# Opening phase of the hybrid layer: input load order, number of k-tiles multiplied before the norm is known, and the hand-written PE order

A Trainium2 kernel in Tile, reviewed for correctness before it was run.

## The reference

~~~python
import math
import jax, jax.numpy as jnp
from jax import lax
import numpy as np
D_MODEL = 1024
BATCH = 1
SEQ = 512
DEPTH = 1
GRID_W = 64
CTX_LEN = 256
EPS = 1e-6
N_MOD = 6
SSD_EXPAND = 2
D_SSD = SSD_EXPAND * D_MODEL
SSD_HEADDIM = 64
SSD_HEADS = D_SSD // SSD_HEADDIM
SSD_GROUPS = 4
SSD_HPG = SSD_HEADS // SSD_GROUPS
SSD_STATE = 128
SSD_CONV = 3
SSD_CHUNK = 128
D_BC = SSD_GROUPS * SSD_STATE
D_XBC = D_SSD + 2 * D_BC
DT_MIN = 1e-3
DT_MAX = 1e-1
ATT_HEADS = 16
ATT_KV_HEADS = 4
ATT_GROUP = ATT_HEADS // ATT_KV_HEADS
ATT_HEADDIM = 64
WINDOW = 128
ATT_BLOCK = 128
D_Q = ATT_HEADS * ATT_HEADDIM
D_KV = ATT_KV_HEADS * ATT_HEADDIM
ROPE_BASE = 10000.0
D_FF = 2816
FFN_CONV = 3
N_BRANCH = 2
Z0 = 0
XBC0 = Z0 + D_SSD
DT0 = XBC0 + D_XBC
Q0 = DT0 + 2 * SSD_HEADS
K0 = Q0 + D_Q
V0 = K0 + D_KV
G0 = V0 + D_KV
D_IN = G0 + N_BRANCH * D_MODEL
kernel_name = 'hybrid_ssd_swa_convffn_dit_block'
def rmsnorm(x, g):
    x32 = x.astype(jnp.float32)
    y = x32 * lax.rsqrt(jnp.mean(x32 * x32, axis=-1, keepdims=True) + EPS)
    return (y * g.astype(jnp.float32)).astype(x.dtype)
def modulate(x, g, shift, scale):
    return rmsnorm(x, g) * (1 + scale) + shift
def dwconv_centred(x, w, b):
    K, C = w.shape
    y = lax.conv_general_dilated(x, w[:, None, :].astype(x.dtype), window_strides=(1,),
                                 padding=[(K // 2, K // 2)],
                                 dimension_numbers=('NWC', 'WIO', 'NWC'),
                                 feature_group_count=C)
    return y + b.astype(x.dtype)
def segsum(a):
    T = a.shape[-1]
    cs = jnp.cumsum(a, axis=-1)
    diff = cs[..., :, None] - cs[..., None, :]
    return jnp.where(jnp.tril(jnp.ones((T, T), dtype=bool)), diff, -jnp.inf)
def ssd_scan(xs, la, bm, cm, h0, with_output):
    f32 = jnp.float32
    Bsz, L, G, R, P = xs.shape
    N = bm.shape[-1]
    T = SSD_CHUNK
    nc = L // T
    xc = xs.astype(f32).reshape(Bsz, nc, T, G, R, P)
    bc = bm.astype(f32).reshape(Bsz, nc, T, G, N)
    cc = cm.astype(f32).reshape(Bsz, nc, T, G, N)
    ac = la.astype(f32).reshape(Bsz, nc, T, G, R).transpose(0, 3, 4, 1, 2)
    cs = jnp.cumsum(ac, axis=-1)
    decay_to_end = jnp.exp(cs[..., -1:] - cs)
    states = jnp.einsum('bcsgn,bgrcs,bcsgrp->bcgrpn', bc, decay_to_end, xc)
    if h0 is None:
        h0 = jnp.zeros((Bsz, G, R, P, N), f32)
    states = jnp.concatenate([h0[:, None].astype(f32), states], axis=1)
    chunk_decay = jnp.exp(segsum(jnp.pad(cs[..., -1], ((0, 0), (0, 0), (0, 0), (1, 0)))))
    states = jnp.einsum('bgrzc,bcgrpn->bzgrpn', chunk_decay, states)
    final = states[:, -1]
    if not with_output:
        return None, final
    cb = jnp.einsum('bclgn,bcsgn->bgcls', cc, bc)
    scores = cb[:, :, None] * jnp.exp(segsum(ac))
    y_diag = jnp.einsum('bgrcls,bcsgrp->bclgrp', scores, xc)
    y_off = jnp.einsum('bclgn,bcgrpn,bgrcl->bclgrp', cc, states[:, :-1], jnp.exp(cs))
    return (y_diag + y_off).reshape(Bsz, L, G, R, P).astype(xs.dtype), final
def ssd_prepare(xbc_raw, dt_raw, conv_w, conv_b, dt_bias, a_log):
    xbc = jax.nn.silu(dwconv_centred(xbc_raw, conv_w, conv_b))
    Bsz, L, _ = xbc.shape
    xs = xbc[..., :D_SSD].reshape(Bsz, L, SSD_GROUPS, SSD_HPG, SSD_HEADDIM)
    bm = xbc[..., D_SSD:D_SSD + D_BC].reshape(Bsz, L, SSD_GROUPS, SSD_STATE)
    cm = xbc[..., D_SSD + D_BC:].reshape(Bsz, L, SSD_GROUPS, SSD_STATE)
    dt = jax.nn.softplus(dt_raw.astype(jnp.float32).reshape(Bsz, L, 2, SSD_HEADS)
                         + dt_bias.astype(jnp.float32))
    la = dt * (-jnp.exp(a_log.astype(jnp.float32)))
    dt = dt.reshape(Bsz, L, 2, SSD_GROUPS, SSD_HPG)
    la = la.reshape(Bsz, L, 2, SSD_GROUPS, SSD_HPG)
    return xs, bm, cm, dt, la
def ssd_bidir(xs, bm, cm, dt, la, h0f, h0b, with_output):
    xf = xs * dt[:, :, 0, :, :, None].astype(xs.dtype)
    xb = xs * dt[:, :, 1, :, :, None].astype(xs.dtype)
    yf, hf = ssd_scan(xf, la[:, :, 0], bm, cm, h0f, with_output)
    yb, hb = ssd_scan(jnp.flip(xb, axis=1), jnp.flip(la[:, :, 1], axis=1), jnp.flip(bm, axis=1),
                      jnp.flip(cm, axis=1), h0b, with_output)
    y = yf + jnp.flip(yb, axis=1) if with_output else None
    return y, hf, hb
def ssd_output(y, xs, z, d_skip, g):
    Bsz, L = y.shape[:2]
    y = y + d_skip.reshape(SSD_GROUPS, SSD_HPG, 1).astype(y.dtype) * xs
    return rmsnorm(y.reshape(Bsz, L, D_SSD) * jax.nn.silu(z), g)
def axial_rope(t, row, col):
    half = ATT_HEADDIM // 2
    inv = ROPE_BASE ** (-jnp.arange(0, half, 2, dtype=jnp.float32) / half)
    def rot(u, pos):
        ang = pos.astype(jnp.float32)[:, None] * inv[None]
        cos = jnp.cos(ang)[None, :, None, :].astype(u.dtype)
        sin = jnp.sin(ang)[None, :, None, :].astype(u.dtype)
        u1, u2 = u[..., :half // 2], u[..., half // 2:]
        return jnp.concatenate([u1 * cos - u2 * sin, u2 * cos + u1 * sin], axis=-1)
    return jnp.concatenate([rot(t[..., :half], row), rot(t[..., half:], col)], axis=-1)
def window_ctx_attention(q, k, v, kc, vc, sink):
    Bsz, L, H, Dh = q.shape
    nb = L // ATT_BLOCK
    scale = Dh ** -0.5
    qb = q.reshape(Bsz, nb, ATT_BLOCK, ATT_KV_HEADS, ATT_GROUP, Dh)
    def band(t):
        tb = t.reshape(Bsz, nb, ATT_BLOCK, ATT_KV_HEADS, Dh)
        tp = jnp.pad(tb, ((0, 0), (1, 1), (0, 0), (0, 0), (0, 0)))
        return jnp.concatenate([tp[:, :-2], tp[:, 1:-1], tp[:, 2:]], axis=2)
    kb, vb = band(k), band(v)
    s_win = jnp.einsum('bnqkgd,bnjkd->bnkgqj', qb, kb) * scale
    s_ctx = jnp.einsum('bnqkgd,bckd->bnkgqc', qb, kc) * scale
    qpos = jnp.arange(nb)[:, None] * ATT_BLOCK + jnp.arange(ATT_BLOCK)[None]
    kpos = (jnp.arange(nb)[:, None] - 1) * ATT_BLOCK + jnp.arange(3 * ATT_BLOCK)[None]
    valid = ((jnp.abs(qpos[:, :, None] - kpos[:, None, :]) <= WINDOW)
             & (kpos >= 0)[:, None, :] & (kpos < L)[:, None, :])
    s_win = jnp.where(valid[None, :, None, None], s_win, -jnp.inf)
    s_sink = jnp.broadcast_to(sink.reshape(1, 1, ATT_KV_HEADS, ATT_GROUP, 1, 1).astype(s_win.dtype),
                              s_win.shape[:-1] + (1,))
    logits = jnp.concatenate([s_win, s_ctx, s_sink], axis=-1).astype(jnp.float32)
    p = jax.nn.softmax(logits, axis=-1).astype(v.dtype)
    nw = 3 * ATT_BLOCK
    Lc = kc.shape[1]
    o = (jnp.einsum('bnkgqj,bnjkd->bnqkgd', p[..., :nw], vb)
         + jnp.einsum('bnkgqc,bckd->bnqkgd', p[..., nw:nw + Lc], vc))
    return o.reshape(Bsz, L, H * Dh)
def ctx_self_attention(q, k, v, sink):
    Bsz, Lc, H, Dh = q.shape
    qg = q.reshape(Bsz, Lc, ATT_KV_HEADS, ATT_GROUP, Dh)
    s = jnp.einsum('bqkgd,bckd->bkgqc', qg, k) * (Dh ** -0.5)
    s_sink = jnp.broadcast_to(sink.reshape(1, ATT_KV_HEADS, ATT_GROUP, 1, 1).astype(s.dtype),
                              s.shape[:-1] + (1,))
    p = jax.nn.softmax(jnp.concatenate([s, s_sink], axis=-1).astype(jnp.float32), axis=-1)
    o = jnp.einsum('bkgqc,bckd->bqkgd', p[..., :Lc].astype(v.dtype), v)
    return o.reshape(Bsz, Lc, H * Dh)
def merge_branches(p, y_ssd, y_att, w_o_ssd, w_o_att, w_out):
    gates = jax.nn.sigmoid(p[..., G0:D_IN])
    g_ssd, g_att = gates[..., :D_MODEL], gates[..., D_MODEL:]
    return (g_ssd * (y_ssd @ w_o_ssd) + g_att * (y_att @ w_o_att)) @ w_out
def token_mixer(h_lat, h_ctx, row, col, w_in, conv_w, conv_b, dt_bias, a_log, d_skip, ssd_g,
                w_o_ssd, w_o_att, sink, w_out, with_ctx_out):
    Bsz, L, _ = h_lat.shape
    Lc = h_ctx.shape[1]
    p_lat = h_lat @ w_in
    p_ctx = h_ctx @ w_in
    xs_c, bm_c, cm_c, dt_c, la_c = ssd_prepare(p_ctx[..., XBC0:DT0], p_ctx[..., DT0:Q0],
                                               conv_w, conv_b, dt_bias, a_log)
    y_c, hf_c, hb_c = ssd_bidir(xs_c, bm_c, cm_c, dt_c, la_c, None, None, with_ctx_out)
    xs_l, bm_l, cm_l, dt_l, la_l = ssd_prepare(p_lat[..., XBC0:DT0], p_lat[..., DT0:Q0],
                                               conv_w, conv_b, dt_bias, a_log)
    y_l, _, _ = ssd_bidir(xs_l, bm_l, cm_l, dt_l, la_l, hf_c, hb_c, True)
    ssd_lat = ssd_output(y_l, xs_l, p_lat[..., Z0:XBC0], d_skip, ssd_g)
    q_l = axial_rope(p_lat[..., Q0:K0].reshape(Bsz, L, ATT_HEADS, ATT_HEADDIM), row, col)
    k_l = axial_rope(p_lat[..., K0:V0].reshape(Bsz, L, ATT_KV_HEADS, ATT_HEADDIM), row, col)
    v_l = p_lat[..., V0:G0].reshape(Bsz, L, ATT_KV_HEADS, ATT_HEADDIM)
    k_c = p_ctx[..., K0:V0].reshape(Bsz, Lc, ATT_KV_HEADS, ATT_HEADDIM)
    v_c = p_ctx[..., V0:G0].reshape(Bsz, Lc, ATT_KV_HEADS, ATT_HEADDIM)
    att_lat = window_ctx_attention(q_l, k_l, v_l, k_c, v_c, sink)
    out_lat = merge_branches(p_lat, ssd_lat, att_lat, w_o_ssd, w_o_att, w_out)
    if not with_ctx_out:
        return out_lat, None
    ssd_ctx = ssd_output(y_c, xs_c, p_ctx[..., Z0:XBC0], d_skip, ssd_g)
    q_c = p_ctx[..., Q0:K0].reshape(Bsz, Lc, ATT_HEADS, ATT_HEADDIM)
    att_ctx = ctx_self_attention(q_c, k_c, v_c, sink)
    out_ctx = merge_branches(p_ctx, ssd_ctx, att_ctx, w_o_ssd, w_o_att, w_out)
    return out_lat, out_ctx
def conv_ffn(h, w_up, conv_w, conv_b, w_down):
    u = dwconv_centred(h @ w_up, conv_w, conv_b)
    a, b = u[..., :D_FF], u[..., D_FF:]
    return (jax.nn.silu(a) * b) @ w_down
def setup_inputs(seed: int = 0) -> dict:
    key = jax.random.key(seed)
    ks = jax.random.split(key, 24)
    f32 = jnp.float32
    def nrm(k, shape, scale):
        return jax.random.normal(k, shape, f32) * scale
    dt0 = jnp.exp(jax.random.uniform(ks[10], (DEPTH, 2, SSD_HEADS), f32,
                                     math.log(DT_MIN), math.log(DT_MAX)))
    return {
        'x': nrm(ks[0], (BATCH, SEQ, D_MODEL), 1.0),
        'c': nrm(ks[1], (BATCH, D_MODEL), 1.0),
        'ctx': nrm(ks[2], (BATCH, CTX_LEN, D_MODEL), 1.0),
        'c_ctx': nrm(ks[3], (D_MODEL,), 1.0),
        'w_mod': nrm(ks[4], (DEPTH, D_MODEL, N_MOD * D_MODEL), 0.5 * D_MODEL ** -0.5),
        'b_mod': nrm(ks[5], (DEPTH, N_MOD * D_MODEL), 0.01),
        'norm1_g': 1.0 + nrm(ks[6], (DEPTH, D_MODEL), 0.05),
        'norm2_g': 1.0 + nrm(ks[7], (DEPTH, D_MODEL), 0.05),
        'w_in': nrm(ks[8], (DEPTH, D_MODEL, D_IN), D_MODEL ** -0.5),
        'ssd_conv_w': nrm(ks[9], (DEPTH, SSD_CONV, D_XBC), SSD_CONV ** -0.5),
        'ssd_conv_b': nrm(ks[11], (DEPTH, D_XBC), 0.01),
        'ssd_dt_bias': dt0 + jnp.log(-jnp.expm1(-dt0)),
        'ssd_a_log': jnp.log(jax.random.uniform(ks[12], (DEPTH, 2, SSD_HEADS), f32, 1.0, 16.0)),
        'ssd_d': 1.0 + nrm(ks[13], (DEPTH, SSD_HEADS), 0.1),
        'ssd_norm_g': 1.0 + nrm(ks[14], (DEPTH, D_SSD), 0.05),
        'w_o_ssd': nrm(ks[15], (DEPTH, D_SSD, D_MODEL), D_SSD ** -0.5),
        'w_o_att': nrm(ks[16], (DEPTH, D_Q, D_MODEL), D_Q ** -0.5),
        'att_sink': nrm(ks[17], (DEPTH, ATT_HEADS), 0.5),
        'w_out': nrm(ks[18], (DEPTH, D_MODEL, D_MODEL), D_MODEL ** -0.5),
        'w_up': nrm(ks[19], (DEPTH, D_MODEL, 2 * D_FF), D_MODEL ** -0.5),
        'ffn_conv_w': nrm(ks[20], (DEPTH, FFN_CONV, 2 * D_FF), FFN_CONV ** -0.5),
        'ffn_conv_b': nrm(ks[21], (DEPTH, 2 * D_FF), 0.01),
        'w_down': nrm(ks[22], (DEPTH, D_FF, D_MODEL), D_FF ** -0.5),
        'final_g': 1.0 + nrm(ks[23], (D_MODEL,), 0.05),
    }
def reference(x, c, ctx, c_ctx, w_mod, b_mod, norm1_g, norm2_g, w_in, ssd_conv_w, ssd_conv_b,
              ssd_dt_bias, ssd_a_log, ssd_d, ssd_norm_g, w_o_ssd, w_o_att, att_sink, w_out,
              w_up, ffn_conv_w, ffn_conv_b, w_down, final_g):
    L = x.shape[1]
    ROWS = L // GRID_W
    row = jnp.broadcast_to(jnp.arange(ROWS)[:, None], (ROWS, GRID_W)).reshape(-1)
    col = jnp.broadcast_to(jnp.arange(GRID_W)[None, :], (ROWS, GRID_W)).reshape(-1)
    for l in range(DEPTH):
        last = l == DEPTH - 1
        mod = jax.nn.silu(c) @ w_mod[l] + b_mod[l]
        sh1, sc1, gt1, sh2, sc2, gt2 = jnp.split(mod[:, None, :], N_MOD, axis=-1)
        mod_c = jax.nn.silu(c_ctx) @ w_mod[l] + b_mod[l]
        csh1, csc1, cgt1, csh2, csc2, cgt2 = jnp.split(mod_c, N_MOD, axis=-1)
        h_lat = modulate(x, norm1_g[l], sh1, sc1)
        h_ctx = modulate(ctx, norm1_g[l], csh1, csc1)
        o_lat, o_ctx = token_mixer(h_lat, h_ctx, row, col, w_in[l], ssd_conv_w[l], ssd_conv_b[l],
                                   ssd_dt_bias[l], ssd_a_log[l], ssd_d[l], ssd_norm_g[l],
                                   w_o_ssd[l], w_o_att[l], att_sink[l], w_out[l], not last)
        x = x + gt1 * o_lat
        x = x + gt2 * conv_ffn(modulate(x, norm2_g[l], sh2, sc2), w_up[l], ffn_conv_w[l],
                               ffn_conv_b[l], w_down[l])
        if not last:
            ctx = ctx + cgt1 * o_ctx
            ctx = ctx + cgt2 * conv_ffn(modulate(ctx, norm2_g[l], csh2, csc2), w_up[l],
                                        ffn_conv_w[l], ffn_conv_b[l], w_down[l])
    return rmsnorm(x, final_g)
_drawn_inputs = setup_inputs
def setup_inputs(seed=0):
    import zlib
    import numpy as np
    out = dict(_drawn_inputs(seed))
    spreads = {}
    factors = {'ctx': 3.87,
     'b_mod': 5.243,
     'norm1_g': 4.355,
     'norm2_g': 3.575,
     'ssd_conv_b': 23.441,
     'ssd_d': 55.552,
     'ssd_norm_g': 6.632,
     'att_sink': 8.0,
     'ffn_conv_b': 8.0}
    for name, (base, spread) in spreads.items():
        noise = np.random.default_rng([zlib.crc32(name.encode()), seed]).standard_normal(out[name].shape)
        drawn = base * np.exp(spread * noise) if base else spread * noise
        out[name] = __import__('jax').numpy.asarray(drawn.astype(out[name].dtype))
    for name, factor in factors.items():
        out[name] = (out[name] * factor).astype(out[name].dtype)
    return out
~~~

## The kernel before

This version passed the check below.

Parts that the change does not touch are left out, as marked.

~~~python
from contextlib import ExitStack
import numpy as np
import concourse.bass as bass
import concourse.tile as tile
from concourse import bacc, bass_utils, mybir
from concourse._compat import with_exitstack
F32 = mybir.dt.float32
F32R = mybir.dt.float32r
U8 = mybir.dt.uint8
AF = mybir.ActivationFunctionType
ALU = mybir.AluOpType
AX = mybir.AxisListType
PSUM = bass.MemoryType.PSUM
DRAM = bass.MemoryType.DRAM
P = 128
D = 1024
L = 512
LC = 256
KT = D // P
EPS = 1e-6
NFF = 22
NEG = -1e30
V_BMOD = 0
V_N1 = 48
V_N2 = 56
V_FG = 64
V_SG = 72
V_CW = 88
V_CB = 160
V_FW = 184
V_FB = 316
NV = 360
# ... lines 33 to 35 left out
def tile_hybrid_layer(
    ctx: ExitStack,
    tc: tile.TileContext,
    xT: bass.AP,
    ctxT: bass.AP,
    cc: bass.AP,
    vecs: bass.AP,
    dta: bass.AP,
    bc: bass.AP,
# ... lines 45 to 67 left out
):
    nc = tc.nc
    V, S, G, T = nc.vector, nc.scalar, nc.gpsimd, nc.tensor
    cpool = ctx.enter_context(tc.tile_pool(name="cpool", bufs=1))
    wpool = ctx.enter_context(tc.tile_pool(name="wpool", bufs=2))
    hpool = ctx.enter_context(tc.tile_pool(name="hpool", bufs=1))
    tpool = ctx.enter_context(tc.tile_pool(name="tpool", bufs=2))
    dpool = ctx.enter_context(tc.tile_pool(name="dpool", bufs=1, space=DRAM))
    banks_ = {}
    def psum_pools(**sizes):
# ... lines 78 to 80 left out
        for name, (n, w) in sizes.items():
            pool = s.enter_context(tc.tile_pool(name="p" + name, bufs=n, space=PSUM, reuse_waits="tile"))
            banks_[name] = pool, w, name
    def bank(name):
        pool, w, tag = banks_[name]
        return pool.tile([P, 512 * w], F32, tag=tag, name=tag)
    psum_pools(acc=(3, 1), mis=(5, 1))
    ctx.callback(lambda: banks_["s"].close())
    def dump(name, ap):
        if dbg is not None and name in dbg:
# ... lines 91 to 95 left out
    TMP = {"ta": 3, "tb": 2, "tc": 2, "te": 2, "tm": 1}
    def tmp(tag):
        return tpool.tile([P, 512], F32, tag=tag, name=tag, bufs=TMP[tag])
# ... lines 99 to 119 left out
    def load_raw(key):
        a, n = src[key]
        r = wpool.tile([P, 1024], F32, tag="raw", name="wraw", bufs=3)
# ... lines 123 to 127 left out
    ELSEWHERE = {}
    def load(key):
# ... lines 130 to 136 left out
        hi = wpool.tile([P, 1024], F32R, tag="whi", name="whi", bufs=2)
        lo = wpool.tile([P, 1024], F32R, tag="wlo", name="wlo", bufs=2)
# ... lines 139 to 155 left out
    BETWEEN = []
# ... lines 157 to 168 left out
    ident = cpool.tile([P, P], F32, name="ident")
    vec = cpool.tile([P, NV], F32, name="vec")
    ccs = cpool.tile([P, KT, 2], F32, name="ccs")
    bcs = cpool.tile([P, 48], F32, name="bcs")
    nsink = cpool.tile([P, 16], F32, name="nsink")
    dtv = cpool.tile([P, 2], F32, name="dtv")
    sel = cpool.tile([P, P], U8, name="sel")
    ones = cpool.tile([P, P], F32, name="ones")
    rmsc = cpool.tile([P, 2], F32, name="rmsc")
    phalf = cpool.tile([P, 4], F32, name="phalf")
    csil = cpool.tile([P, KT, 2], F32, name="csil")
    half = cpool.tile([P, NV - V_CW], F32, name="half")
    a1 = cpool.tile([P, KT, 2], F32, name="a1")
    bp1 = cpool.tile([P, KT], F32, name="bp1")
    mod2 = cpool.tile([P, 32], F32, name="mod2")
    ta_d = dpool.tile([8, P, L], F32, name="ta_d")
    ts_d = dpool.tile([8, P, L], F32, name="ts_d")
    zs_d = dpool.tile([16, P, L], F32, name="zs_d")
    ao_d = dpool.tile([8, P, L], F32, name="ao_d")
    yz_d = dpool.tile([16, P, L], F32, name="yz_d")
    cs_d = dpool.tile([64, L], F32, name="cs_d")
    dt_d = dpool.tile([64, L + LC], F32, name="dt_d")
    tt_d = dpool.tile([64, 4], F32, name="tt_d")
    wt_d = dpool.tile([4, 6, P, 1040], F32, name="wt_d")
    sp_d = dpool.tile([3, 6, P, 2, 2, 256], F32, name="sp_d")
    def col(base, i):
        return vec[:, base + i : base + i + 1]
    def hcol(base, i):
        return half[:, base - V_CW + i : base - V_CW + i + 1]
# ... lines 198 to 205 left out
    def rms_root(ps, nblk, eps):
        rs = cpool.tile([P, 4], F32, tag="rs", name="rs", bufs=2)
        ms = cpool.tile([P, 4], F32, tag="ms", name="ms", bufs=2)
        V.tensor_scalar_add(ms[:, :nblk], ps[:, :nblk], eps)
        G.tensor_tensor(rs[:, :nblk], ms[:, :nblk], phalf[:, :nblk], ALU.pow)
        return rs
    def rms_spread(rs, nblk, late=False, new=None):
        pb = (new or misb)()
        for i in range(nblk):
            m = T.transpose(pb[:, i * P : (i + 1) * P], rs[:, i : i + 1].to_broadcast([P, P]), ident)
            if i == 0 and late:
                tc.keep_in_program_order(m)
        return pb
    def rms_finish(ps, nblk, eps):
        return rms_spread(rms_root(ps, nblk, eps), nblk)
    def rms_sums_of(parts, nblk, c, eps, new=None, late=False):
        ps = (new or misb)()
        for n, part in enumerate(parts):
            rms_sums(ps, part, nblk, c, n == 0, n == len(parts) - 1, late)
        return rms_root(ps, nblk, eps)
    def rms_scale(parts, nblk, c, eps, new=None):
        return rms_spread(rms_sums_of(parts, nblk, c, eps, new), nblk, new=new)
    def in_sbuf(pb, nblk, name):
        full = hpool.tile([P, nblk * P], F32, tag="rbc%d" % nblk, name=name)
        S.copy(full, pb[:, : nblk * P])
        return full
    hlh = hpool.tile([P, KT, L], F32R, tag="hlh", name="hlh")
    hll = hpool.tile([P, KT, L], F32R, tag="hll", name="hll")
    hch = hpool.tile([P, KT, LC], F32R, tag="hch", name="hch")
    hcl = hpool.tile([P, KT, LC], F32R, tag="hcl", name="hcl")
    LAT = lambda ps: (ps[:, :L], hlh, hll)
    CTX = lambda ps: (ps[:, :LC], hch, hcl)
    ssq = hpool.tile([P, L], F32, name="ssq")
    apool = ExitStack()
    ap = apool.enter_context(tc.tile_pool(name="apool", bufs=1))
    cosb = ap.tile([P, L], F32, name="cosb")
    sinb = ap.tile([P, L], F32, name="sinb")
    winm = ap.tile([P, 896], F32, name="winm")
    NU, NG = 3, 5
    first = {}
    gates = []
    with tc.tile_pool(name="spool", bufs=1) as sp:
        xs_ = sp.tile([P, KT, L], F32, name="xsb")
        xc_ = sp.tile([P, KT, LC], F32, name="xcb")
        csil32 = sp.tile([P, KT, 32], F32, name="csil32")
        s32 = sp.tile([P, KT, 32], F32, name="s32")
        s1 = s32[:, :, 0:2]
        still = sp.tile([P, 256], F32R, name="still")
        sel2 = sp.tile([P, 2], F32, name="sel2")
        sel4 = sp.tile([P, 4], F32, name="sel4")
        gb = cpool.tile([P, 8], F32, name="gb")
        def load_mod(i):
            t = sp.tile([P, 4, 256], F32, tag="wm", name="wm", bufs=6)
            nc.sync.dma_start(t, wm1[i].rearrange("p (k c) -> p k c", k=4))
            return t
        def load_w0(j):
            r = sp.tile([P, 640], F32, tag="w0", name="w0", bufs=4)
            nc.sync.dma_start(r, w0[j])
            return r
        def load_x(k):
            nc.sync.dma_start(xs_[:, 2 * k : 2 * k + 2, :], xT[k].rearrange("p (k t) -> p k t", k=2))
        nc.sync.dma_start(ccs, cc)
        mod_raw = {i: load_mod(i) for i in range(2)}
        nc.sync.dma_start(ident, ident_d)
        nc.sync.dma_start(vec, vecs)
        w0_raw = {0: load_w0(0)}
        load_x(0)
        for j in (1, 2):
            mod_raw.update({i: load_mod(i) for i in (2 * j, 2 * j + 1)})
            w0_raw[j] = load_w0(j)
            load_x(j)
        load_x(3)
        G.memset(raw(still), 1.0)
        G.memset(csil32, 0.0)
        G.memset(s32, 0.0)
        G.memset(phalf, -0.5)
        G.memset(rmsc[:, 0:1], 1.0 / D)
        G.memset(rmsc[:, 1:2], 0.5 / D)
        V.memset(ones, 1.0)
        S.activation(csil, ccs, AF.Tanh, scale=0.5)
        V.scalar_tensor_tensor(csil, csil, 1.0, ccs, ALU.add, ALU.mult)
        V.tensor_scalar_mul(csil, csil, 0.5)
        V.tensor_copy(csil32[:, :, 0:2], csil)
        V.tensor_reduce(sel2, ident.rearrange("p (g i) -> p i g", g=4)[:, 0:2, :], axis=AX.X, op=ALU.add)
        V.tensor_copy(sel4, ident.rearrange("p (g i) -> p g i", g=4)[:, :, 0])
        n1 = vec[:, V_N1 : V_N1 + KT]
        V.scalar_tensor_tensor(bp1, vec[:, V_BMOD + 8 : V_BMOD + 16], 1.0, n1, ALU.add, ALU.mult)
        pmod, pbias = accb(), accb()
        pg = [misb() for _ in range(NG)]
        def mod_rows(j):
            for u in range(2):
                i = 2 * j + u
                w = mod_raw.pop(i) if i in mod_raw else load_mod(i)
                for k in range(4):
                    z = slice(32 * k, 32 * k + 32)
                    T.matmul(pmod[z, 0:256], csil32[:, 4 * u + k, :], w[:, k, :], start=u == 0, stop=u == 1)
            row = tmp("tm")[:, :256]
            tc.keep_in_program_order(S.copy(row, pmod[:, 0:256]))
            if j + 1 < KT and j + 1 not in w0_raw:
                w0_raw[j + 1] = load_w0(j + 1)
            W[j] = split_w(j)
            return row
        def mod_cols(j, row):
            for i in range(2):
                T.matmul(pmod[:, 256 + 2 * i : 258 + 2 * i], row[:, i * P : (i + 1) * P], sel2, start=True, stop=True)
            S.activation(a1[:, j, :], pmod[:, 258:260], AF.Identity, scale=col(V_N1, j), bias=bp1[:, j : j + 1])
            S.activation(s1[:, j, :], pmod[:, 256:258], AF.Identity, bias=col(V_BMOD, j))
        def split_w(j):
            hi = sp.tile([P, 640], F32R, tag="w0h", name="w0h", bufs=2)
            lo = sp.tile([P, 640], F32R, tag="w0l", name="w0l", bufs=2)
            split(w0_raw[j], 640, hi, lo)
            return hi, lo
        def squares(x_, q, n, ks):
            for k in ks:
                sq = tmp(("ta", "tb")[k % 2])[:, :n] if k else q
# ... lines 321 to 329 left out
        def scaled(j):
            ah = sp.tile([P, L], F32R, tag="ah", name="ah", bufs=2)
            al = sp.tile([P, L], F32R, tag="al", name="al", bufs=2)
            a = a1[:, j, 0:1]
            S.activation(ah, xs_[:, j, :], AF.Copy, scale=a)
            V.scalar_tensor_tensor(al, xs_[:, j, :], a, raw(ah), ALU.mult, ALU.subtract)
            return ah, al
        def products(j, w, h, gs=range(NG)):
            st, en = j == 0, j in (NU - 1, KT - 1)
            for a, b in ((0, 0), (0, 1), (1, 0)):
                for i in gs:
# ... lines 341 to 344 left out
        def shifts(j):
            for g in range(3):
                n = 256 if g < 2 else P
                T.matmul(
                    pbias[32 * g : 32 * g + 32, 0:n], s32[:, j, :], w0_raw[j][:, 256 * g : 256 * g + n],
                    start=j == 0, stop=j == NU - 1,
                )
        r, W, H = {}, {}, {}
        unread = accb()
        cq = tmp("te")[:, :LC]
        def prep(j):
            if j < NU:
                H[j] = scaled(j)
            else:
                norm(j, 0, xs_, r["l"], hlh, hll)
                H[j] = hlh[:, j, :], hll[:, j, :]
        def sums(x, q, n):
            r[x] = rms_sums_of([q], n, 0, EPS, new=accb)
        def spread(x, n):
            r[x] = in_sbuf(rms_spread(r[x], n, new=accb), n, "r_" + x)
        def hold(n):
            for _ in range(n):
                T.matmul(unread[:, :256], still[:, :P], still, start=True, stop=True)
        def scale_banks():
            V.tensor_scalar_mul(half, vec[:, V_CW:NV], 0.5)
            for i in range(NG):
                V.tensor_tensor(pg[i], pg[i], r["l"], ALU.mult)
        def bias_rows():
            row = r["row"] = tmp("tc")[:, :256]
            S.copy(row[0:96, 0:P], pbias[0:96, 0:P])
            S.copy(row[0:64, P:256], pbias[0:64, P:256])
        def bias_cols():
            row = r["row"]
            T.matmul(pbias[:, 256:259], row[0:96, 0:P], sel4[0:96, 0:3], start=True, stop=True)
            T.matmul(pbias[:, 259:261], row[0:64, P:256], sel4[0:64, 0:2], start=True, stop=True)
            for v, n in ((0, 3), (1, 2)):
                S.activation(gb[:, v : v + 2 * n - 1 : 2], pbias[:, 256 + 3 * v : 256 + 3 * v + n], AF.Copy, scale=0.5)
        def load_ctx():
            for u in range(2):
                nc.sync.dma_start(xc_[:, 4 * u : 4 * u + 4, :], ctxT[u].rearrange("p (k t) -> p k t", k=4))
        def load_next():
            first["w"] = [load(("k", 0)), load(("q", 0))]
            self_ = sp.tile([P, P], F32, name="self_")
            nc.sync.dma_start(self_, sel_d)
            V.tensor_copy(sel, self_)
            for d, s in ((cosb, cos_d), (sinb, sin_d), (winm, win_d), (bcs, bc.partition_broadcast(P)), (dtv, dta)):
                nc.sync.dma_start(d, s)
            V.tensor_scalar_mul(nsink, bcs[:, 32:48], -1.0)
        rows = {}
        does = {
            "A": lambda j: rows.update({j: mod_rows(j)}),
            "B": lambda j: mod_cols(j, rows.pop(j)),
            "H": prep,
            "Z": shifts,
            "N": lambda j: norm(j, 0, xs_, r["l"], hlh, hll),
        }
        calls = {
            "sq_0": lambda: squares(xs_, ssq, L, range(2)),
            "sq_1": lambda: squares(xs_, ssq, L, range(2, 4)),
            "sq_2": lambda: squares(xs_, ssq, L, range(4, 5)),
            "sq_3": lambda: squares(xs_, ssq, L, range(5, 8)),
            "hold": lambda: hold(18),
            "keep": lambda: hold(6),
            "sq_c": lambda: squares(xc_, cq, LC, range(4)),
            "sq_d": lambda: squares(xc_, cq, LC, range(4, 8)),
            "sum_l": lambda: sums("l", ssq, 4),
            "sum_c": lambda: sums("c", cq, 2),
            "put_l": lambda: spread("l", 4),
            "put_c": lambda: spread("c", 2),
            "scale": scale_banks,
            "rows": bias_rows,
            "cols": bias_cols,
            "ctx": load_ctx,
            "next": load_next,
        }
        order = """
            hold A0 keep B0 H0 sq_0 keep Z0 P0:02 A1 P0:24 B1 H1 sq_1 P0:45 P1:01 A2 sq_2 P1:13 B2 H2 sq_3 P1:35 Z1 P2:01 sum_l A3
            P2:13 B3 put_l H3 P2:35 Z2 scale A4 rows ctx P3:02 B4 H4 cols P3:24 A5 sq_c P3:45 B5 H5 P4:03 A6 P4:35 B6 H6 sq_d
            P5:03 A7 N0 P5:35 B7 H7 P6:02 sum_c N1 P6:25 put_c N2 P7:05 next
        """
        with tc.manual_schedule(engines={mybir.EngineType.PE}):
            for what in order.split():
                if what in calls:
                    calls[what]()
                elif what[0] == "P":
                    j = int(what[1])
                    products(j, W[j], H[j], range(int(what[3]), int(what[4])))
                else:
                    does[what[0]](int(what[1]))
        for i in range(NG):
            t = tmp("tb")
            S.activation(t, pg[i], AF.Tanh, scale=0.5, bias=gb[:, i : i + 1])
            nc.sync.dma_start(ts_d[i], t)
        for j in range(KT):
            norm(j, 1, xc_, r["c"], hch, hcl)
    dump("h", raw(hlh[:, 0, :]))
    def z_step(i):
        def fn(w):
            ps = accb()
            gemm([LAT(ps)], w)
            t = tmp("tb")
            S.activation(t, ps, AF.Tanh, scale=0.5)
            o = tmp("te")
            V.scalar_tensor_tensor(o, t, 1.0, ps, ALU.add, ALU.mult)
            nc.sync.dma_start(zs_d[i], o)
        return [("z", i)], fn
    def g_step(i):
        def fn(w):
            ps = accb()
            gemm([LAT(ps)], w)
            t = tmp("tb")
            S.activation(t, ps, AF.Tanh, scale=0.5)
            nc.sync.dma_start((ts_d if i < 8 else ta_d)[i % 8], t)
        return [("g", i)], fn
    macc = {}
    def m_step(i):
        cg, kk = i // 4, i % 4
        def fn(r):
# ... lines 463 to 476 left out
            elif kk == 3:
# ... lines 478 to 481 left out
                V.tensor_reduce(mod2[:, z], ps.rearrange("p (c q) -> p c q", c=4), axis=AX.X, op=ALU.add)
                V.tensor_tensor(mod2[:, z], mod2[:, z], vec[:, V_BMOD + 16 + 4 * cg : V_BMOD + 20 + 4 * cg], ALU.add)
        return [("m", i)], fn
    a2pool = ExitStack()
    a2p = a2pool.enter_context(tc.tile_pool(name="a2pool", bufs=1, reuse_waits="tile"))
    att_pool = ExitStack()
    attp = att_pool.enter_context(tc.tile_pool(name="attpool", bufs=1, side="right", reuse_waits="tile"))
    att = attp.tile([P, 8, L], F32, name="att")
    khi = attp.tile([P, 4, 768], F32R, name="khi")
    klo = attp.tile([P, 4, 768], F32R, name="klo")
    kt = [k.rearrange("p a b -> p (a b)")[:, i * L : (i + 1) * L] for k in (khi, klo) for i in range(6)]
    atth, attl = kt[0:4] + [None] * 2 + kt[4:6], kt[6:10] + [None] * 2 + kt[10:12]
    vst = a2p.tile([P, 6, 4, P], F32R, name="vst")
# ... lines 495 to 520 left out
    KL, KC = slice(0, L), slice(L, 768)
# ... lines 522 to 533 left out
    Q, F = {}, {}
    def q_high(r, t):
        q = [attp.tile([P, L], F32R, tag="q", name="q", bufs=7) for _ in range(2)]
        S.copy(q[0], r)
        Q.update({2 * t: q[0], 2 * t + 1: q[1]})
    def q_low(r, t):
        q = Q[2 * t], Q[2 * t + 1]
# ... lines 541 to 575 left out
    ATOMS = {}
# ... lines 577 to 581 left out
    DONE = {"PE": 0.16, "ACT": 0.0, "DVE": 0.0, "DMA": 0.0}
    NEXT = {"PE": 0.0, "ACT": 0.095, "DVE": 0.083}
# ... lines 584 to 634 left out
    def block_atoms(n, turned):
# ... lines 636 to 638 left out
        parts = (con, lat) if b == 3 else (lat, con)
        cols = parts[0] + parts[1]
        w, c = len(cols) * P, len(cols)
        o0 = P if w == 640 else 0
        m = winm[:, 0:512] if b == 3 else winm[:, 896 - w :]
        d = {"pt": {}, "pth": {}, "ptl": {}, "p": {}, "ps": {}}
        R = 1000 * n
        def score(i):
            h = 4 * j + i
            if i == 0:
                d["mneg"] = a2p.tile([P, 4], F32, tag="mneg", name="mneg", bufs=2)
                d["den"] = a2p.tile([P, 4], F32, tag="den", name="den", bufs=2)
# ... lines 651 to 659 left out
        def least(i):
            h = 4 * j + i
            p = d["p"][i] = a2p.tile([P, 640], F32, tag="p", name="p", bufs=NP_)
# ... lines 663 to 669 left out
        def sink():
            d["es"] = a2p.tile([P, 4], F32, tag="es", name="es", bufs=2)
# ... lines 672 to 685 left out
        def high(x):
            d["pth"][x] = a2p.tile([P, L], F32R, tag="pth", name="pth", bufs=2)
            S.copy(d["pth"][x], d["pt"][x])
        def low(x):
            d["ptl"][x] = a2p.tile([P, L], F32R, tag="ptl", name="ptl", bufs=2)
            V.tensor_tensor(d["ptl"][x], d["pt"][x], raw(d["pth"][x]), ALU.subtract)
        def values(x, y):
            if x == 0 and y == "pth":
                d["po"] = bank("po")
            T.matmul(
                d["po"], vst[:, cols[x], j, :], d[y][x], start=x == 0 and y == "pth", stop=x == c - 1 and y == "ptl"
            )
        def out_low():
# ... lines 699 to 746 left out
    def product_atoms(g, key, accs):
# ... lines 748 to 760 left out
        def high():
# ... lines 762 to 764 left out
            d["w"] = [wpool.tile([P, 1024], F32R, tag=x, name=x, bufs=2) for x in ("whi", "wlo")]
# ... lines 766 to 768 left out
        def rope_part(f):
            scale = -0.125 if kind == "k" else 1.0
            if f == "ctx":
                d["rc"] = tmp("te")
                S.activation(d["rc"][:, :LC], d["pc"][:, :LC], AF.Copy, scale=scale)
# ... lines 774 to 829 left out
        if kind == "k":
            atom("tc", "ACT", 0.38, ["G%s.-1" % G_], R - 2e6, lambda: rope_part("ctx"))
        atom("x" + G_, "DVE", 0.69, ["t" + G_] + was, R - 2e6, lambda: rope_part("cos"))
        atom("y" + G_, "DVE", 1.4, ["t" + G_, "x" + G_], R - 2e6, lambda: rope_part("add"))
# ... lines 834 to 855 left out
    def tables():
        d, prev = {}, []
        def op(name, engine, cost, fn, needs=None, rank=2e7):
            atom("D" + name, engine, cost, ["D" + n for n in (prev[-1:] if needs is None else needs)], rank, fn, late=True)
            prev.append(name)
        def rows(a, x):
            return 64 * a + 32 * x, 64 * a + 32 * x + 32
        def begin():
            for n in ("v", "e", "u", "u2", "ln", "X", "U"):
                d[n] = ep.tile([P, 384], F32, tag="d" + n, name="d" + n)
            d["deep"] = ep.tile([P, 384], U8, tag="ddeep", name="ddeep")
            d["nA"], d["tt"] = (cpool.tile([P, n], F32, name=x) for n, x in ((1, "nA"), (3, "tt")))
            d["tb"] = cpool.tile([P, 256], F32, name="tb")
            for a in range(2):
                for x in range(2):
                    r0, r1 = rows(a, x)
                    nc.sync.dma_start(d["v"][r0:r1, :], dt_d[32 * a : 32 * a + 32, 384 * x : 384 * x + 384])
            d["dt"], d["la"], d["cs"] = d["u2"], d["e"], d["u"]
# ... lines 874 to 893 left out
        def ends(a):
            cs3 = d["cs"].rearrange("p (c t) -> p c t", t=P)
            V.tensor_copy(d["tt"][64 * a : 64 * a + 64, :], cs3[64 * a : 64 * a + 64, :, 0 if a else P - 1])
            for x in range(2):
                (r0, r1), n = rows(a, x), 128 if x else 384
                z = slice(32 * a, 32 * a + 32)
                nc.sync.dma_start(cs_d[z, 384 * x : 384 * x + n], d["cs"][r0:r1, :n])
# ... lines 901 to 906 left out
        def through(a):
            (r0, r1), x, y = rows(a, 1), 2 - (not a), 1 + (not a)
            la = d["la"][r0:r1, x * P : (x + 1) * P]
            V.tensor_scalar(la, la, d["tt"][r0:r1, y : y + 1], None, ALU.add)
# ... lines 911 to 967 left out
    def split_atoms():
        def put(k, x):
            if x[k] is None:
                x[k] = attp.tile([P, L], F32R, tag="q", name="q", bufs=7)
# ... lines 972 to 1000 left out
    NP_ = 7
    BESIDE = [("q", 2), ("q", 3), ("z", 0), ("z", 1), ("k", 1), ("q", 4), ("z", 2), ("z", 3), ("q", 5), ("z", 4)]
    BESIDE += [("q", 6), ("z", 5), ("z", 6), ("q", 7)] + [("z", i) for i in range(7, 14)] + [("oa", 0), ("oa", 1)]
    OLD = len(BESIDE)
    BESIDE += [("oa", i) for i in range(2, 6)] + [("z", 14)] + [("oa", i) for i in range(6, 8)]
    RAW = []
    fill = [z_step(i) for i in range(16)] + [g_step(i) for i in range(NG, 16)]
    n2, n3 = 15, 26
    turned, accs = turn_atoms(), []
# ... lines 1010 to 1018 left out
    with tc.manual_schedule(engines={mybir.EngineType.PE, mybir.EngineType.Activation, mybir.EngineType.DVE}):
# ... lines 1020 to 1027 left out
        tabp = bpool.enter_context(tc.tile_pool(name="tabp", bufs=1, reuse_waits="tile"))
        TX, TU = (tabp.tile([P, 4, 2, 32], F32, name=n) for n in ("TX", "TU"))
        TD = tabp.tile([P, 6, 2, 32], F32, name="TD")
        TT = tabp.tile([P, 4, 32], F32, name="TT")
        eT = tabp.tile([P, 64, 4], F32, name="eT")
        ep = epool.enter_context(tc.tile_pool(name="epool", bufs=1, reuse_waits="tile"))
# ... lines 1034 to 1039 left out
    bp = bpool.enter_context(tc.tile_pool(name="bpool", bufs=1, reuse_waits="tile"))
    zpool = ExitStack()
    zp = zpool.enter_context(tc.tile_pool(name="zpool", bufs=1, side="right", reuse_waits="tile"))
# ... lines 1043 to 1058 left out
    GR = [{} for _ in range(4)]
    TURN = []
# ... lines 1061 to 1067 left out
    def proj_steps(g):
        d = GR[g]
        def b_fn(w):
            d["xs"] = bp.tile([P, 4, 512], F32, tag="xs", name="xs", bufs=2)
            d["xsc"] = bp.tile([P, 2, 512], F32, tag="xsc", name="xsc", bufs=1)
            d["Bkc"] = bp.tile([P, 2, P], F32, tag="Bkc", name="Bkc", bufs=2)
            d["Bk"] = bp.tile([P, 4, P], F32, tag="Bk", name="Bk", bufs=2)
            d["BT"] = bp.tile([P, L], F32, tag="BT", name="BT", bufs=2)
# ... lines 1076 to 1084 left out
        def c_fn(w):
            d["CT"] = bp.tile([P, L], F32, tag="CT", name="CT", bufs=2)
# ... lines 1087 to 1112 left out
    SQUARES = []
    def square(late=True):
        yz = SQUARES.pop(0)
        if "ssq" not in F:
            F["ssq"] = [ssq]
            tc.keep_in_program_order(S.activation(ssq, yz, AF.Square))
        else:
            if not late:
                sq = tmp(("te", "tc")[len(F["ssq"]) % 2])
                S.activation(sq, yz, AF.Square)
                F["ssq"].append(sq)
                return
            sq = bp.tile([P, 512], F32, tag="th", name="sq", bufs=2)
            tc.keep_in_program_order(S.activation(sq, yz, AF.Square))
            G.tensor_tensor(ssq, ssq, sq, ALU.add)
    def ssd_steps(g):
        d = GR[g]
        def weigh(x, c, w):
            xw = bp.tile([P, 512], F32, tag="xw", name="xw", bufs=2)
            V.tensor_tensor(h8(xw), h8(x[:, c, :]), bc64(w), ALU.mult)
            return xw
        def new_state(dr):
            return bp.tile([P, 512], F32, tag="st%d" % dr, name="st", bufs=4 if dr else 2)
# ... lines 1136 to 1145 left out
        def states():
# ... lines 1147 to 1173 left out
            d["z"] = zp.tile([P, 4, L], F32, tag="z", name="z", bufs=2)
            for ct in range(4):
                nc.sync.dma_start(d["z"][:, ct, :], zs_d[4 * g + ct])
        def chunk_in(c):
# ... lines 1178 to 1180 left out
            for dr in range(2):
                f = bp.tile([P, 8, P], F32, tag="fb", name="fb", bufs=4)
# ... lines 1183 to 1190 left out
            cbd = bp.tile([P, 1], F32, tag="cbd", name="cbd", bufs=2)
            junk = hpool.tile([P, 2 * P], F32, tag="rbc2", name="junk")[:, :P]
# ... lines 1193 to 1195 left out
            coef = bp.tile([P, 8], F32, tag="coef", name="coef", bufs=2)
            V.scalar_tensor_tensor(coef, TT[:, c, 8 * g : 8 * g + 8], cbd, bcs[:, 8 * g : 8 * g + 8], ALU.mult, ALU.add)
            d["E"], d["coef"] = [], coef
            for q in range(2):
                E = bp.tile([P, 4, P], F32, tag="E", name="E", bufs=3)
                eb = hpool.tile([P, L], F32, tag=("q2", "rbc4")[q], name="eb")
# ... lines 1202 to 1212 left out
        def chunk_out(c):
# ... lines 1214 to 1229 left out
            dx = tmp("tc") if g == 3 and c % 2 else bp.tile([P, 512], F32, tag="tf", name="dx", bufs=1)
# ... lines 1231 to 1279 left out
    cp = c1pool.enter_context(tc.tile_pool(name="c1pool", bufs=1, reuse_waits="tile"))
    ldt = [cp.tile([P, L], F32, name="ld%d" % i) for i in range(3)]
    yh, yl = [None] * 4, [None] * 4
    for i, n in ((0, "h"), (3, "h"), (0, "l"), (1, "h"), (1, "l"), (2, "h"), (2, "l"), (3, "l")):
        (yh if n == "h" else yl)[i] = cp.tile([P, 4, L], F32R, name="y%s%d" % (n, i))
    def y_split(ks):
        for k in ks:
            if k < 12:
                t = tmp("ta") if k < 3 else ldt[k % 3] if k % 6 < 3 else cp.tile([P, L], F32, tag="ld", name="ld", bufs=3)
# ... lines 1289 to 1294 left out
            if k == 2:
                for sq in F["ssq"][1:]:
                    tc.keep_in_program_order(V.tensor_tensor(ssq, ssq, sq, ALU.add))
    mh = hpool.tile([P, 8, L], F32R, tag="hlh", name="mh")
    ml = hpool.tile([P, 8, L], F32R, tag="hll", name="ml")
    def merge_rows(o):
        ld = []
        for i, s in enumerate((ts_d, ta_d, ao_d)):
            t = ldt[i] if o % 2 else cp.tile([P, L], F32, tag="ld", name="ld", bufs=3)
# ... lines 1304 to 1322 left out
    def second_piece():
        t = zp.tile([P, 2, 1024], F32R, tag="z", name="z", bufs=2)
        return t[:, 0, :], t[:, 1, :]
    ELSEWHERE["os", 4] = second_piece
    def os_first(x):
        def fn(*w):
            if x == 0:
                F["os"] = accb(), accb()
            else:
                rows = [merge_rows(o) for o in range(2)]
            first = [(0, o, range(4)) for o in range(2)] if x else [(0, i % 2, (i // 2,)) for i in range(8)]
            with tc.manual_schedule(engines={mybir.EngineType.PE}):
# ... lines 1335 to 1339 left out
            if x == 0:
                F["rm"] = rms_sums_of([ssq], 4, 1, 4.0 * EPS, late=True)
            else:
                for o, r in enumerate(rows):
                    merge(F["os"][o], *r, o)
        return [("os", x), ("os", 2 + x)], fn
# ... lines 1346 to 1354 left out
    x1 = [hpool.tile([P, 4, L], F32, tag=t, name="x1") for t in ("hch", "hcl")]
    q2 = hpool.tile([P, L], F32, name="q2")
    g1h = cpool.tile([P, 8], F32, name="g1h")
    a2 = cpool.tile([P, 8], F32, name="a2")
    def vectors():
        V.scalar_tensor_tensor(a2, mod2[:, 16:24], 1.0, vec[:, V_N2 : V_N2 + 8], ALU.add, ALU.mult)
    HL = L // 2
    HALF = [slice(0, HL), slice(HL, L)]
# ... lines 1363 to 1391 left out
    def piece_in(tag):
        def fn():
            t = cp.tile([P, 2, 1024], F32R, tag=tag, name="wlast")
# ... lines 1395 to 1398 left out
    def out_step(o):
        def fn(w):
            xt = tmp("te")
            nc.sync.dma_start(xt, xT[o // 2, :, (o % 2) * L : (o % 2 + 1) * L])
            ps = accb()
            gemm([(ps, mh, ml)], w)
# ... lines 1405 to 1410 left out
    def out_last(*w):
        xt = [cp.tile([P, L], F32, tag="ld", name="ld", bufs=3) for _ in range(3)]
        for i, o in enumerate((5, 6, 7)):
            nc.sync.dma_start(xt[i], xT[o // 2, :, (o % 2) * L : (o % 2 + 1) * L])
        pf = F["pf"] = misb()
        F["r2"] = []
# ... lines 1417 to 1446 left out
    def close_c1():
        c1pool.close()
        zpool.close()
        c2 = F["c2"] = ctx.enter_context(tc.tile_pool(name="c2pool", bufs=1, reuse_waits="tile"))
        for n in ("xh", "xl", "yh", "yl"):
            F[n] = c2.tile([P, 2, NP2, HL], F32R, tag=n, name="f" + n)
        F["g2"] = [hpool.tile([P, L], F32, tag=t, name="g2") for t in ("q2", "rbc4")]
# ... lines 1454 to 1467 left out
    def pair_operands(a, b, p):
        g, j = divmod(p, 2)
        a11, a21, a12, a22 = a[:, HALF[0]], a[:, HALF[1]], b[:, HALF[0]], b[:, HALF[1]]
        hi, lo, n = (tpool.tile([P, L], F32R, tag="te", name="te", bufs=TMP["te"]) for _ in range(3))
# ... lines 1472 to 1488 left out
    def up_second(a, pb, t):
# ... lines 1490 to 1494 left out
        if t % 2 == 0:
            F["even"] = F["c2"].tile([P, L], F32, tag="even", name="even")
# ... lines 1497 to 1500 left out
    def far_piece():
        return tuple(F["c2"].tile([P, 1024], F32R, tag="ww", name="ww", bufs=2) for _ in range(2))
# ... lines 1503 to 1536 left out
    ORDER = ("p1", "p3", "p6", "p7", "p5", "p2", "p4")
    WEIGHT = {"p1": wdn[0], "p2": wdn[2], "p3": wdn[3], "p5": wt_d[0], "p7": wt_d[1], "p6": wt_d[2], "p4": wt_d[3]}
    KEPT = {"p7": ("x", 0), "p6": ("x", 1), "p1": ("y", 0), "p5": ("y", 1)}
    SENT = {"p3": 0, "p2": 1, "p4": 2}
    ITEMS = [(n, g) for n in ORDER for g in range(6)]
    AHEAD = 4
    READY = {}
    def pairs(g):
        return 2 if g < 5 else 1
    def prepared(i):
        n, g = ITEMS[i]
        w = 512 * pairs(g)
        r = wpool.tile([P, 1024], F32, tag="raw", name="wraw", bufs=3)
# ... lines 1550 to 1552 left out
        elif i % 5 < 2:
            hi, lo = (wpool.tile([P, 1024], F32R, tag=t, name=t, bufs=2) for t in ("whi", "wlo"))
# ... lines 1555 to 1559 left out
    def operand(i):
        n, g = ITEMS[i]
        if n in SENT:
            if n != "p3":
                x = F["ring"][(g if n == "p2" else g + 2) % 4 if ITEMS[i] < ("p4", 4) else g]
            elif g % 4 < 2:
                x = F["c2"].tile([P, 2, 2, HL], F32R, tag="ww", name="ww", bufs=2)
# ... lines 1567 to 1573 left out
    def down(w0):
        one_pool()
        F["wa"], F["wb"] = (hpool.tile([P, 4, 1024], F32R, tag=t, name="dnw") for t in ("hlh", "hll"))
# ... lines 1577 to 1611 left out
        def space():
            F["ring"] = F["c2"].tile([P, 2, NP2, HL], F32R, tag="xl", name="ring").rearrange("p a b c -> p (a b c)")
# ... lines 1614 to 1617 left out
            F["fg"] = F["c2"].tile([P, 2, NP2, HL], F32, tag="xh", name="fgb").rearrange("p a b c -> p (a b c)")[:, :D]
            nc.sync.dma_start(F["fg"], fg.partition_broadcast(P))
        def rows(t, c):
            b = accb()
            for o in range(4):
                T.transpose(b[:, o * P : (o + 1) * P], x1[c][:, o, tok(t)], ident)
            return b
        XO = {}
        def square_sum(t, c, y):
            S.activation(tmp("tm"), y, AF.Square, scale=1.0 / 32.0, accum_out=ss3[:, t, c : c + 1])
            XO[t, c] = y
        def update(t, c, y, x=None):
            x = rows(t, c) if x is None else x
            V.tensor_tensor(y, y, F["g2"][c], ALU.mult)
            V.tensor_tensor(y, y, x, ALU.add)
            square_sum(t, c, y)
        def root(t):
            rs = cpool.tile([P, 4], F32, tag="rs", name="rs", bufs=2)[:, :1]
            ms = cpool.tile([P, 4], F32, tag="ms", name="ms", bufs=2)[:, :1]
# ... lines 1637 to 1646 left out
        with tc.manual_schedule(engines={mybir.EngineType.PE}):
# ... lines 1648 to 1663 left out
            product(
                "p2", e, True, True,
                {
                    (0, 1): lambda: update(0, 1, f[0]),
                    (1, 1): lambda: update(1, 1, f[1]),
                    (2, 1): lambda: update(2, 1, hs[0]),
                    (3, 1): lambda: update(3, 1, hs[1]),
                },
            )
            for t in range(2):
                V.tensor_tensor(sa[t], e[t], sa[t], ALU.subtract)
            def early(t):
                x = rows(2 + t, 0)
                V.tensor_tensor(sb[t], sb[t], F["g2"][0], ALU.mult)
                V.tensor_tensor(sb[t], x, sb[t], ALU.subtract)
# ... lines 1679 to 1696 left out
            product(
                "p4", h, False, True,
                {
                    (0, 1): lambda: update(0, 0, sa[0]), (1, 1): lambda: update(1, 0, sa[1]),
                    (2, 0): third, (4, 0): fourth, (5, 0): lambda: result(0), (5, 1): lambda: result(1),
                },
            )
    CH = [slice(0, 512), slice(512, 1024)]
# ... lines 1705 to 1722 left out
    )
def _cols(w, cols):
    n = len(cols) // P
    k = w.shape[0] // P
    return np.ascontiguousarray(w[:, cols].reshape(k, P, n, P).transpose(2, 1, 0, 3).reshape(n, P, k * P))
def _per_channel(v):
    return v.reshape(-1, P).T
def pack(
    x, c, ctx, c_ctx, w_mod, b_mod, norm1_g, norm2_g, w_in, ssd_conv_w, ssd_conv_b, ssd_dt_bias, ssd_a_log, ssd_d,
    ssd_norm_g, w_o_ssd, w_o_att, att_sink, w_out, w_up, ffn_conv_w, ffn_conv_b, w_down, final_g,
):
    f = lambda a: np.asarray(a)
    x, c, ctx, c_ctx, w_mod, w_in = f(x), f(c), f(ctx), f(c_ctx), f(w_mod)[0], f(w_in)[0]
    w_o_ssd, w_o_att, w_out, w_up, w_down = f(w_o_ssd)[0], f(w_o_att)[0], f(w_out)[0], f(w_up)[0], f(w_down)[0]
    ca = np.ascontiguousarray
# ... lines 1738 to 1742 left out
    A = np.arange
    d = {}
    d["xT"] = ca(x[0].T.reshape(4, 2, P, L).transpose(0, 2, 1, 3).reshape(4, P, 2 * L))
    d["ctxT"] = ca(ctx[0].T.reshape(2, 4, P, LC).transpose(0, 2, 1, 3).reshape(2, P, 4 * LC))
    d["cc"] = ca(np.stack([c[0], c_ctx], 1).reshape(KT, P, 2).transpose(1, 0, 2))
    cw, fw = f(ssd_conv_w)[0], f(ffn_conv_w)[0]
    d["vecs"] = ca(
        np.concatenate(
            [_per_channel(f(a)) for a in (b_mod[0], norm1_g[0], norm2_g[0], final_g, ssd_norm_g[0])]
# ... lines 1752 to 1782 left out
    d["cos_d"] = ca(np.tile(cos, (4, 1)))
    d["sin_d"] = ca(np.tile(np.concatenate([-sin, sin]), (2, 1)))
# ... lines 1785 to 1792 left out
def kernel(**inputs):
    arrays = pack(**inputs)
    nc = bacc.Bacc("TRN2", target_bir_lowering=False, num_devices=1)
    aps = {k: nc.dram_tensor(k, a.shape, mybir.dt.from_np(a.dtype), kind="ExternalInput").ap() for k, a in arrays.items()}
    out = nc.dram_tensor("out", (L, D), F32, kind="ExternalOutput").ap()
# ... lines 1798 to 1803 left out
~~~

## The change

The opening phase multiplies the first gate columns by modulated but not yet RMS-normalised input, then scales the PSUM banks once the root is known. The change raises the number of such k-tiles, `NU`, from 3 to 4, so the PE has more work before it needs the sum of squares. The first x tiles arrive singly, only the leading `vec` columns load early, and the rest of `vec` comes last. The squares groups and the `order` string are redistributed to match.

~~~diff
--- before.py
+++ after.py
@@ -240,9 +240,9 @@
     ap = apool.enter_context(tc.tile_pool(name="apool", bufs=1))
     cosb = ap.tile([P, L], F32, name="cosb")
     sinb = ap.tile([P, L], F32, name="sinb")
     winm = ap.tile([P, 896], F32, name="winm")
-    NU, NG = 3, 5
+    NU, NG = 4, 5
     first = {}
     gates = []
     with tc.tile_pool(name="spool", bufs=1) as sp:
         xs_ = sp.tile([P, KT, L], F32, name="xsb")
@@ -263,19 +263,25 @@
             nc.sync.dma_start(r, w0[j])
             return r
         def load_x(k):
             nc.sync.dma_start(xs_[:, 2 * k : 2 * k + 2, :], xT[k].rearrange("p (k t) -> p k t", k=2))
+        def load_tile(k):
+            nc.sync.dma_start(xs_[:, k, :], xT[k // 2, :, k % 2 * L : k % 2 * L + L])
         nc.sync.dma_start(ccs, cc)
         mod_raw = {i: load_mod(i) for i in range(2)}
         nc.sync.dma_start(ident, ident_d)
-        nc.sync.dma_start(vec, vecs)
+        nc.sync.dma_start(vec[:, :V_N2], vecs[:, :V_N2])
         w0_raw = {0: load_w0(0)}
-        load_x(0)
-        for j in (1, 2):
-            mod_raw.update({i: load_mod(i) for i in (2 * j, 2 * j + 1)})
-            w0_raw[j] = load_w0(j)
-            load_x(j)
+        load_tile(0)
+        mod_raw.update({i: load_mod(i) for i in (2, 3)})
+        w0_raw[1] = load_w0(1)
+        load_tile(1)
+        mod_raw.update({i: load_mod(i) for i in (4, 5)})
+        w0_raw[2] = load_w0(2)
+        load_x(1)
+        load_x(2)
         load_x(3)
+        nc.sync.dma_start(vec[:, V_N2:], vecs[:, V_N2:])
         G.memset(raw(still), 1.0)
         G.memset(csil32, 0.0)
         G.memset(s32, 0.0)
         G.memset(phalf, -0.5)
@@ -398,12 +404,12 @@
             "Z": shifts,
             "N": lambda j: norm(j, 0, xs_, r["l"], hlh, hll),
         }
         calls = {
-            "sq_0": lambda: squares(xs_, ssq, L, range(2)),
-            "sq_1": lambda: squares(xs_, ssq, L, range(2, 4)),
-            "sq_2": lambda: squares(xs_, ssq, L, range(4, 5)),
-            "sq_3": lambda: squares(xs_, ssq, L, range(5, 8)),
+            "sq_0": lambda: squares(xs_, ssq, L, range(1)),
+            "sq_1": lambda: squares(xs_, ssq, L, range(1, 2)),
+            "sq_2": lambda: squares(xs_, ssq, L, range(2, 4)),
+            "sq_3": lambda: squares(xs_, ssq, L, range(4, 8)),
             "hold": lambda: hold(18),
             "keep": lambda: hold(6),
             "sq_c": lambda: squares(xc_, cq, LC, range(4)),
             "sq_d": lambda: squares(xc_, cq, LC, range(4, 8)),
@@ -417,11 +423,11 @@
             "ctx": load_ctx,
             "next": load_next,
         }
         order = """
-            hold A0 keep B0 H0 sq_0 keep Z0 P0:02 A1 P0:24 B1 H1 sq_1 P0:45 P1:01 A2 sq_2 P1:13 B2 H2 sq_3 P1:35 Z1 P2:01 sum_l A3
-            P2:13 B3 put_l H3 P2:35 Z2 scale A4 rows ctx P3:02 B4 H4 cols P3:24 A5 sq_c P3:45 B5 H5 P4:03 A6 P4:35 B6 H6 sq_d
-            P5:03 A7 N0 P5:35 B7 H7 P6:02 sum_c N1 P6:25 put_c N2 P7:05 next
+            hold A0 keep B0 H0 sq_0 keep Z0 P0:02 A1 P0:23 B1 H1 sq_1 P0:35 A2 P1:02 B2 H2 sq_2 P1:25 Z1 P2:02 A3 P2:23 B3 H3 sq_3
+            P2:35 Z2 P3:02 sum_l P3:23 A4 put_l P3:35 Z3 scale rows B4 H4 A5 P4:02 cols P4:23 B5 H5 P4:35 A6 ctx sq_c P5:02 B6 H6
+            P5:24 A7 sq_d N0 P5:45 B7 H7 P6:02 sum_c N1 P6:25 put_c N2 P7:05 next
         """
         with tc.manual_schedule(engines={mybir.EngineType.PE}):
             for what in order.split():
                 if what in calls:
~~~

## The check

The check is the build for the chip, then a run in the instruction-level simulator with its race detector on. The run must end, and the outputs must be finite and agree with the reference within bounds. The ways it can end:

A. it passes
B. a data race: two accesses to the same memory (SBUF, PSUM or DRAM) that nothing orders, a PSUM bank conflict among them
C. a semaphore race: a wait that different increments can meet, or an increment or clear that is not ordered with a wait and can change what the wait sees
D. deadlock or hang: instructions wait on each other for ever, whether the build finds the cycle, the simulator stops, or the run times out
E. NaN or inf turns up in an output or on the way
F. wrong values: finite, but they differ from the reference by more than the check allows
G. a read of memory that was never written or still holds another tile's data, or an access out of bounds
H. the build refuses the kernel: no space, an operand or instruction that the hardware rules do not allow, or a check of the builder such as low-precision accumulation
I. the chip stops the program with an error

## The review, before the run

**Least trusted place: who writes `hlh[:, 3, :]` and `hll[:, 3, :]`.** `prep(j)` has two branches.
- For `j < NU` it runs `H[j] = scaled(j)`, which fills only the temporary tiles `ah` and `al`.
- Otherwise it runs `norm(j, 0, xs_, r["l"], hlh, hll)`, which fills the lasting slices.

Slices skipped by `prep` must be filled later by the `N` entries of `order`. With `NU = 3`, H3 to H7 wrote slices 3 to 7 and `N0 N1 N2` wrote 0 to 2, so all eight were covered.

With `NU = 4`, H4 to H7 write slices 4 to 7. The new string still holds only `N0`, `N1` and `N2`; a token-by-token reading finds no `N3`. Slices written are {0, 1, 2, 4, 5, 6, 7}, so slice 3 of both halves has no writer in this phase. The closing loop `norm(j, 1, xc_, r["c"], hch, hcl)` fills only the context tiles.

The opening products survive, because `P3` uses `ah`/`al`. Later work is different: `z_step` and `g_step` call `gemm([LAT(ps)], w)` with `LAT` naming whole `hlh` and `hll`, and the k and q projections need the same latent operand. Their contraction runs over all KT = 8 tiles, so a matmul takes `hlh[:, 3, :]` as operand.

`hlh` is the first tile of its tag in `hpool`, opened near the start, so no older tile owned those bytes. They are never-written SBUF, which the simulator fills with NaN. Tile cannot supply a dependency on a write that does not exist. The first symptom is the uninitialised read; if the tool reports only its consequence, that is NaN in a projection bank.

**PSUM accumulation: safe.** `products` ends its first group at `j == NU - 1`, now P3. `P3:35` precedes `scale`, and P4 comes after it. The DVE rescale leaves the written bits set (Trainium skill, "PSUM — Partial Sum Buffer"), so later matmuls accumulate as before. Every P0 to P7 covers gates 0 to 4 exactly once, for example `P3:02 P3:23 P3:35`.

**Bias bank: safe.** Z0 to Z3 all appear; Z0 starts, Z3 stops, and `rows` follows Z3. `cols` writes columns 256 to 260 only after `rows` has traced its reads.

**`acc` slots: safe.** The pool has 3 banks. `pmod` and `pbias` stay live; `unread` ends at the second `keep`, freeing one bank for `sum_l`, then `put_l`. `cols` frees `pbias` well before `sum_c`.

**`w0`, 4 slots: safe.** Loads 4, 5, 6 and 7 at A3, A4, A5 and A6 reuse tiles 0, 1, 2 and 3, whose last PE readers Z0, Z1, Z2 and Z3 come earlier.

**`w0h`/`w0l`, 2 slots: safe.** A2 to A6 each follow the whole P(j-2). A7 precedes `P5:45`, but its PE matmuls do not need the W7 split, so the PE reaches `P5:45` and the slot frees. The old order did the same.

**`ah`/`al`, 2 slots: safe.** H2 follows all of P0, and H3 follows all of P1.

**Row `tm`, 1 slot: safe.** Each B(j) precedes A(j+1).

**Loads: safe.** `load_tile` 0 and 1, then `load_x` 1 to 3, cover all eight x tiles with [128, 512] slices for the single ones. The first `vec` piece, columns 0 to 55, covers `V_BMOD` and `V_N1`. The rest covers `V_CW` onward, which `scale_banks` reads under a tracked dependency.

**Squares: safe.** Ranges 0, 1, 2–3 and 4–7 cover eight tiles, all before `sum_l`. `put_l` precedes `scale` and H4, so `r["l"]` is ready.

No new race, semaphore or instruction legality issue appears. Tile generates the waits, and the PE order contains no cycle.

Chances: A 3%, B 1%, C 0%, D 3%, E 36%, F 3%, G 52%, H 2%, I 0%.

Forecast: G.

## The result

The version read memory that it had not written, or went out of bounds.

~~~text
RuntimeError: Attempt to read data for sbuf tensor hlh_100 (id: 21) accessed memory that's uninitialized
~~~

## The repair

A later version passed the same check. Against the failing version:

~~~diff
--- before.py
+++ after.py
@@ -420,19 +420,19 @@
             "scale": scale_banks,
             "rows": bias_rows,
             "cols": bias_cols,
             "ctx": load_ctx,
             "next": load_next,
         }
         order = """
             hold A0 keep B0 H0 sq_0 keep Z0 P0:02 A1 P0:23 B1 H1 sq_1 P0:35 A2 P1:02 B2 H2 sq_2 P1:25 Z1 P2:02 A3 P2:23 B3 H3 sq_3
             P2:35 Z2 P3:02 sum_l P3:23 A4 put_l P3:35 Z3 scale rows B4 H4 A5 P4:02 cols P4:23 B5 H5 P4:35 A6 ctx sq_c P5:02 B6 H6
-            P5:24 A7 sq_d N0 P5:45 B7 H7 P6:02 sum_c N1 P6:25 put_c N2 P7:05 next
+            P5:24 A7 sq_d N0 P5:45 B7 H7 P6:02 sum_c N1 P6:25 put_c N2 P7:03 N3 P7:35 next
         """
         with tc.manual_schedule(engines={mybir.EngineType.PE}):
             for what in order.split():
                 if what in calls:
                     calls[what]()
                 elif what[0] == "P":
                     j = int(what[1])
                     products(j, W[j], H[j], range(int(what[3]), int(what[4])))
                 else:
~~~

## Why

**The fault.** The change raises the number of tiles multiplied before the norm is known, `NU, NG = 4, 5`, and does not extend the list of tiles normalised afterwards.

The two depend on each other through `prep`. For `j < NU` it runs `H[j] = scaled(j)`, which fills only the temporary tiles `ah` and `al`. For every other `j` it runs `norm(j, 0, xs_, r["l"], hlh, hll)` and takes `hlh[:, j, :], hll[:, j, :]` as the operand. An `N` token in `order` makes the same `norm` call, and that is how the tiles skipped by `prep` get their lasting copy.

**The count.** The `H` tokens run from H0 to H7 in both versions.

- Before: H3 to H7 fill slices 3 to 7, and N0, N1, N2 fill 0 to 2. All eight are written.
- After: H4 to H7 fill slices 4 to 7, and the new string still has only N0, N1 and N2. Slice 3 of `hlh` and of `hll` is never written.

The closing loop `norm(j, 1, xc_, r["c"], hch, hcl)` writes only the context pair and does not help.

**How the message arises.** P3 itself is sound, since it multiplies `ah` and `al`. Later steps such as `z_step` and `g_step` pass the whole of `hlh` and `hll` through `gemm([LAT(ps)], w)`, where `LAT` is `(ps[:, :L], hlh, hll)`. An instruction that takes slice 3 finds bytes that nothing wrote, and the tool stops with `sbuf tensor hlh_100 (id: 21) accessed memory that's uninitialized`. No semaphore or ordering is at fault, because there is no write to wait for.

**The repair.** It changes one line of `order`: `P7:05` becomes `P7:03 N3 P7:35`. The token `N3` cures the fault, because it runs the missing `norm` for `j = 3`. It stands after `put_l`, so `r["l"]` already holds the spread root. The data is produced properly, so the repair does more than silence the check.

The split of P7 only makes a place for `N3`. Gates 0 to 2 and then 3 to 4 are the same five gates as `range(0, 5)`, and each gate has its own bank in `pg`, so the accumulation is unchanged. By that reading, `N3` placed whole before or after `P7:05` would also supply the slice (not run).

**What has nothing to do with it.** The repaired version keeps `NU = 4`, `load_tile`, the two-piece load of `vec`, the new ranges of squares and the rest of the new order. It passes, so none of these fails this check.

**Not settled.** The message gives neither the instruction nor the slice, and the bodies of `norm`, `gemm` and the k and q projections are left out above. Which reader came first, and why `hlh` is named and not `hll`, is therefore open. Slice 3 follows from the token count and from the one-token cure.

## On a chip

Yes: the matmuls would take whatever bytes lay in slice 3 of `hlh` and `hll`, so every later latent projection that takes slice 3 from them would be wrong (the five opening gates take `ah`/`al` for that tile), with finite or non-finite numbers depending on those bytes. This rests on the code, which has no writer for the slice; no run on a chip is shown, and what SBUF would hold there is not shown either.

## The review in hindsight

The forecast was right in letter and cause. The deciding step was to list the writers of each slice under the new constant: "Slices written are {0, 1, 2, 4, 5, 6, 7}, so slice 3 of both halves has no writer in this phase." It also separated the opening products, which use `ah`/`al`, from the later readers of the lasting tiles, so a correct P3 did not hide the gap. It then ruled out an older tile on those bytes and so chose an uninitialised read ahead of stale data.

At least two statements went beyond the code printed: that the k and q projections "need the same latent operand", and that the contraction "runs over all KT = 8 tiles", are inferences, since the bodies of those projections and of `gemm` are left out. The argument did not need the first, because `z_step` and `g_step` show `LAT` directly; it did rest on the second, which the tool message bears out as far as some read of unwritten `hlh` bytes. The places marked safe are consistent with the repaired version, which keeps them and passes this check.

## What to carry to other kernels

When a constant moves the border between two ways of producing a tile, list every slice and name its writer on each side of the border. A hand-written schedule string does not follow the constant, so its tokens must be counted against the new value. A temporary that feeds the first consumer can be correct while the lasting copy read by later consumers was never written, so check the two separately.
